# A change to a kernel

A Trainium2 kernel in raw Bass. Each change is traced through the code before it is run; then its result is given, and at the end why.

## The inputs

From the reference program:

~~~python
D_MODEL = 1024
BATCH = 1
SEQ = 1024
DEPTH = 2
DEC_BATCH = 8
DEC_SEQ = 16
PAST_LEN = 256
CHUNK = 64
Q_BLOCK = 128
HEAD_DIM = 64
FOX_HEADS = 4
FOX_DIM = FOX_HEADS * HEAD_DIM
FORGET_BIAS_INIT = 3.0
MLA_HEADS = 8
MLA_NOPE = 64
MLA_ROPE = 32
MLA_V = 64
MLA_Q_RANK = 256
MLA_KV_RANK = 128
MLA_DIM = MLA_HEADS * MLA_V
ROPE_THETA = 10000.0
SWA_HEADS = 4
SWA_KV_HEADS = 2
SWA_DIM = SWA_HEADS * HEAD_DIM
WINDOW = 128
WINDOW_CHUNKS = WINDOW // CHUNK
REL_BUCKETS = 32
REL_MAX_DIST = 128
D_MIX = FOX_DIM + MLA_DIM + SWA_DIM
D_FF = 4 * D_MODEL
SPLIT_SIZES = (FOX_DIM, FOX_DIM, FOX_DIM, FOX_HEADS,
               MLA_Q_RANK, MLA_KV_RANK, MLA_ROPE,
               SWA_DIM, SWA_KV_HEADS * HEAD_DIM, SWA_KV_HEADS * HEAD_DIM)
D_IN = sum(SPLIT_SIZES)
NEG_INF = -1e30
EPS = 1e-6
kernel_name = 'hybrid_fox_mla_swa_stream_step'
_drawn_inputs = setup_inputs
def setup_inputs(seed: int = 0) -> dict:
    key = jax.random.key(seed)
    ks = jax.random.split(key, 23)
    nrm = lambda k, shape, scale=1.0: scale * jax.random.normal(k, shape, jnp.float32)
    swa_len = min(WINDOW, PAST_LEN)
    return {
        'x_prompt': nrm(ks[0], (BATCH, SEQ, D_MODEL)),
        'x_sample': nrm(ks[1], (DEC_BATCH, DEC_SEQ, D_MODEL)),
        'cache_fox_k': nrm(ks[2], (DEPTH, DEC_BATCH, PAST_LEN, FOX_HEADS, HEAD_DIM)),
        'cache_fox_v': nrm(ks[3], (DEPTH, DEC_BATCH, PAST_LEN, FOX_HEADS, HEAD_DIM)),
        'cache_fox_logf': jax.nn.log_sigmoid(FORGET_BIAS_INIT + nrm(ks[4], (DEPTH, DEC_BATCH, PAST_LEN, FOX_HEADS))),
        'cache_mla_ckv': nrm(ks[5], (DEPTH, DEC_BATCH, PAST_LEN, MLA_KV_RANK)),
        'cache_mla_krope': nrm(ks[6], (DEPTH, DEC_BATCH, PAST_LEN, MLA_ROPE)),
        'cache_swa_k': nrm(ks[7], (DEPTH, DEC_BATCH, swa_len, SWA_KV_HEADS, HEAD_DIM)),
        'cache_swa_v': nrm(ks[8], (DEPTH, DEC_BATCH, swa_len, SWA_KV_HEADS, HEAD_DIM)),
        'w_in': nrm(ks[9], (DEPTH, D_MODEL, D_IN), D_MODEL ** -0.5),
        'b_forget': FORGET_BIAS_INIT + nrm(ks[10], (DEPTH, FOX_HEADS), 0.5),
        'g_q_a': 1.0 + nrm(ks[11], (DEPTH, MLA_Q_RANK), 0.05),
        'w_uq': nrm(ks[12], (DEPTH, MLA_Q_RANK, MLA_HEADS * (MLA_NOPE + MLA_ROPE)), MLA_Q_RANK ** -0.5),
        'g_kv_a': 1.0 + nrm(ks[13], (DEPTH, MLA_KV_RANK), 0.05),
        'w_ukv': nrm(ks[14], (DEPTH, MLA_KV_RANK, MLA_HEADS * (MLA_NOPE + MLA_V)), MLA_KV_RANK ** -0.5),
        'swa_sinks': nrm(ks[15], (DEPTH, SWA_HEADS), 0.5),
        'w_out': nrm(ks[16], (DEPTH, D_MIX, D_MODEL), D_MIX ** -0.5),
        'g_attn': 1.0 + nrm(ks[17], (DEPTH, D_MODEL), 0.05),
        'g_mlp': 1.0 + nrm(ks[18], (DEPTH, D_MODEL), 0.05),
        'w_up': nrm(ks[19], (DEPTH, D_MODEL, D_FF), D_MODEL ** -0.5),
        'w_down': nrm(ks[20], (DEPTH, D_FF, D_MODEL), D_FF ** -0.5),
        'rel_bias': nrm(ks[21], (REL_BUCKETS, SWA_HEADS), 0.5),
        'g_final': 1.0 + nrm(ks[22], (D_MODEL,), 0.05),
    }
def setup_inputs(seed=0):
    import zlib
    import numpy as np
    out = dict(_drawn_inputs(seed))
    spreads = {}
    factors = {'g_q_a': 8.0, 'swa_sinks': 38.98}
    for name, (base, spread) in spreads.items():
        noise = np.random.default_rng([zlib.crc32(name.encode()), seed]).standard_normal(out[name].shape)
        drawn = base * np.exp(spread * noise) if base else spread * noise
        out[name] = __import__('jax').numpy.asarray(drawn.astype(out[name].dtype))
    for name, factor in factors.items():
        out[name] = (out[name] * factor).astype(out[name].dtype)
    return out
~~~

## The kernel

This version passes the check below. Parts that the changes do not touch are left out, as marked.

~~~python
from contextlib import ExitStack
import concourse.bass as bass
from concourse import mybir
ALU = mybir.AluOpType
ACT = mybir.ActivationFunctionType
AX_X = mybir.AxisListType.X
F32 = mybir.dt.float32
F32R = mybir.dt.float32r
BF16 = mybir.dt.bfloat16
P = 128
D = 1024
DEPTH = 2
NPT = 8
NT = NPT + 1
# ... lines 15 to 18 left out
FOX_H, MLA_H, SWA_H = 4, 8, 4
# ... lines 20 to 47 left out
HEADS = {"fox": FOX_H, "swa": SWA_H, "mla": MLA_H}
# ... lines 49 to 67 left out
    _fox, _swa = tile_units("fox", _t), tile_units("swa", _t)
# ... lines 69 to 92 left out
GROUP_OF = {_u: g for g, us in enumerate(GROUPS) for _u in us}
# ... lines 94 to 98 left out
def scores_behind(kind, t):
    return max(u for u, unit in enumerate(UNITS) if unit[0] == kind and unit[1] == t) + 1
def group_of_chunk(ch):
    return GROUP_OF[max(u for u in ATTN if CHUNK0[u] <= ch)]
def group_ending(u):
    return GROUP_OF[u] if u in GROUP_OF and GROUPS[GROUP_OF[u]][-1] == u else None
ITEMS = [("mla", s) for s in range(STREAMS)] + [("swa", p) for p in range(4)] + [("fox", p) for p in range(4)]
KINDS = ("mla", "swa", "fox")
FIRST = {kind: ITEMS.index((kind, 0)) for kind in KINDS}
NI = len(ITEMS)
NFOX_SWA_END = max(n for n, u in UNIT_OF.items() if UNITS[u][0] != "mla") + 1
# ... lines 110 to 116 stand in the diff
    def __init__(self, sem, per_layer, before=0):
        self.sem, self.per_layer, self.before = sem, per_layer, before
    def at(self, layer, k):
        return layer * self.per_layer + (k + self.before)
class Chain:
    def __init__(self, eng, steps, layer):
        self.eng, self.steps, self.layer, self.k = eng, steps, layer, 0
    def link(self, ins):
# ... lines 125 to 129 left out
def hybrid_step(nc, a, c, o):
    (y_p, y_s, fk_p, fv_p, lf_p, ckv_p, kr_p, sk_p, sv_p, fk_s, fv_s, lf_s, ckv_s, kr_s, sk_s, sv_s) = o
    with ExitStack() as ctx:
        first = 16512
        def at(name, offset, shape, dt=F32):
            return nc.alloc_sbuf_tensor_at(name, shape, dt, offset=first + offset)
# ... lines 136 to 138 left out
        Z = HT + 2 * KC * TOK * 4
# ... lines 140 to 168 left out
        minus8 = keep("minus8", [P, FOX_H])
        b_bc = keep("b_bc", [P, FOX_H])
# ... lines 171 to 178 left out
        ffz = keep("ffz", [P, NT, FOX_H])
        ff_t = keep("ff_t", [P, NT, FOX_H])
        ff_l = keep("ff_l", [P, NT, FOX_H])
        logf = keep("logf", [P, NT, FOX_H])
        cs = keep("cs", [P, NT, 2, 16])
        NRM = Z + 41472
        LATT = NRM + 20480
        keysF = at("keysF", Z, [P, FOX_H, NPT * P])
        newF = at("newF", Z + 16384, [P, 4, P])
        Vf = at("Vf", Z + 18432, [P, NT, 256])
        keysS = at("keysS", Z + 27648, [P, 2, NPT * P])
        newS = at("newS", Z + 39936, [P, 3, P])
        hbuf = [at(f"hbuf{i}", Z + 18432 + i * 4096, [P, D]) for i in range(2)]
        g1_bc = at("g1_bc", RING + 40960, [P, D])
        zc = at("zc", NRM, [P, NT, 416])
        Vs = at("Vs", NRM + 14976, [P, NT, 128])
# ... lines 195 to 203 stand in the diff
        x = at("x", Z + 36864, [P, NT, D])
        m0_hi = at("m0_hi", Z + 28672, [P, KC, P], F32R)
        m0_lo = at("m0_lo", Z + 32768, [P, KC, P], F32R)
        mixin = [at(f"mixin{i}", Z + i * 4096, [P, D]) for i in range(4)]
        Bf = at("Bf", Z, [P, KC, 512])
        T3_lo = at("T3_lo", Z, [P, 4, 512], F32R)
        T4_lo = at("T4_lo", Z + 8192, [P, 4, 512], F32R)
        h2buf = [at(f"h2buf{i}", Z + 16384 + i * 4096, [P, D]) for i in range(2)]
# ... lines 212 to 241 left out
        nb8 = at("nb8", HT + 49152, [P, FOX_H, NPT * P])
# ... lines 243 to 246 left out
        lb = [at(f"lb{i}", RING + i * 2048, [P, FOX_H, P]) for i in range(2)]
        krt = at("krt", LATT + 8192, [P, 2, NT, 16])
# ... lines 249 to 259 left out
        queriesF = at("queriesF", Z + 35840, [P, 2, 2, 2, P])
        queriesS = at("queriesS", NRM + 8192, [P, 2, 2, 2, P])
# ... lines 262 to 268 left out
        lb8 = at("lb8", HT + 41984, [P, 2, FOX_H, NEW])
        lbs = at("lbs", HT + 42496, [P, 2, STREAMS, FOX_H, NEW])
# ... lines 271 to 275 left out
        lf_c = at("lf_c", HT + 67584, [P, STREAMS, 2, FOX_H])
# ... lines 277 to 283 left out
        qbdf = at("qbdf", NRM, [P, 2, STREAMS, FOX_H, NEW])
        qlat = at("qlat", NRM + 14976, [P, STREAMS, MLA_H, NEW])
        qbds = at("qbds", LATT + 9216, [P, STREAMS, SWA_H, NEW])
# ... lines 287 to 305 left out
            return ps[:, i * 512:(i + n) * 512]
        constA = at("constA", Z, [P, P])
        onehot = at("onehot", Z + 1024, [32, 384])
        relb = at("relb", Z + 2560, [32, SWA_H])
        relbb = at("relbb", Z + 2592, [32, SWA_H, P])
        skew = at("skew", Z + 4640, [P, SWA_H, 384])
        xs_d = nc.dram_tensor("residual_scratch", [NT, P, D], F32).ap()
        xm_d = nc.dram_tensor("residual_scratch2", [NT, P, D], F32).ap()
# ... lines 314 to 320 stand in the diff
        const_in = signal("const_in", 0)
        pro = signal("prologue_steps", 0)
        pro_tab = signal("prologue_bias_table", 0)
        pro_pool = signal("prologue_pool", 0)
        skew_out = signal("skew_out", 0)
        raw_in = [signal(f"w_raw_in{i}", 16 * PC // 2) for i in range(2)]
        hi_done = signal("w_hi_done", PC)
        lo_done = signal("w_lo_done", PC, before=2)
# ... lines 329 to 334 left out
        stg_ev = signal("stg_transposed_copied", 18)
        stg_out = [signal(f"stg_out{i}", 16 * n) for i, n in enumerate((6, 5))]
# ... lines 337 to 353 left out
        tab_ok = signal("stream_bias_table", 3)
        lb_ok = signal("lb_done", NPT)
        nb_mm = signal("nb_product", NPT)
        nb_ok = signal("nb_done", NPT)
        kv_mm = signal("kv_product", 24)
        kv_dve = signal("kv_copied_dve", 12)
        kv_act = signal("kv_copied_act", 12)
        sc_mm = signal("scores_ready", len(UNITS))
# ... lines 362 to 368 stand in the diff
        pt_dve = signal("probsT_copied_dve", (NCHUNK + 1) // 2)
        pt_act = signal("probsT_copied_act", NCHUNK // 2)
        norm_ok = signal("probs_normalised", NATTN)
        pv_mm = signal("values_product", len(GROUPS))
        o_ev = signal("heads_out_done", len(GROUPS))
        mix_out = [signal(f"mix_out{i}", 16 * NPT // 2) for i in range(2)]
        cache_in = {"mla": signal("cache_mla_in", 16 * (3 + STREAMS)), "swa": signal("cache_swa_in", 16 * 10),
                    "fox": signal("cache_fox_in", 16 * 5)}
# ... lines 377 to 402 left out
        xm_out = [signal(f"x_mid_out{i}", 16 * n) for i, n in enumerate((2, NT - 2))]
# ... lines 404 to 429 left out
        toks = [slice(t * P, (t + 1) * P) for t in range(NT)]
# ... lines 431 to 433 left out
        def out_piece(l, half, j):
            return a["w_out"][l, 2 * j * P:(2 * j + 2) * P, half * 512:(half + 1) * 512].rearrange(
# ... lines 436 to 445 left out
        def quarter(i):
            return slice(i * P, (i + 1) * P)
# ... lines 448 to 465 left out
            if name == "streams":
                return ras[:], sas_hi[:], sas_lo[:]
            k = A_SLOT[name]
            return ra[A_ROW[name]][:], sa_hi[k][:], sa_lo[k][:]
        gF_view = a["g_final"].rearrange("(o d) -> o d", o=1).broadcast_to([P, D])
        def h2bank(t):
            return bank(2 * (min(t, NT - 2) % 2), 2)
        def stg(m):
            return (stg0 if m < NT else stg3)[m % 2]
# ... lines 475 to 481 stand in the diff
            return sum(1 for n in range(m % 2, m, 2) if n < NT or n >= 2 * NT - 2)
        def kv_keys(n):
            return 2 * (n // 4) + n % 2, n // 2 % 2, slice(HD * (n % 2), HD * (n % 2) + HD)
        def copy_kv(copy, n):
            if n < 16:
                h, b, rows = kv_keys(n)
                return copy(kTm[0:HD, h, b * 512:(b + 1) * 512], bank(4 + n % 4)[rows, :])
# ... lines 489 to 500 left out
        def _(sp):
            def load(dst, src, sem):
                sp.dma_start(dst, src).then_inc(sem.sem, 16)
            for dst, src in ((relb, a["rel_bias"]), (onehot, c["onehot"]), (identF, c["ident"]), (constA, c["cmask"])):
                load(dst[:], src, const_in)
# ... lines 506 to 511 left out
            for l in range(DEPTH):
                def piece(i, src):
                    sp.wait_ge(lo_done.sem, lo_done.at(l, i - 1))
                    w = src.shape[-1] * (src.shape[1] if len(src.shape) == 3 else 1)
                    dst = raw[i % 2][:, 0:w]
                    if len(src.shape) == 3:
                        dst = dst.rearrange("p (k n) -> p k n", k=src.shape[1])
                    load(dst, src, raw_in[i % 2])
# ... lines 520 to 524 left out
                    if l == 0 and j == 1:
                        load_first((2, 3))
                if l == 0:
                    load_first(range(4, NT))
                    load(cs[:], c["cos_sin"], cs_in)
                else:
                    sp.wait_ge(dn_ev.sem, dn_ev.at(l * NS, 0))
                    for t in range(NT):
# ... lines 533 to 538 stand in the diff
                load(sink_bc[:], a["swa_sinks"][l].unsqueeze(0).broadcast_to([P, SWA_H]), small_in)
                for r in range(P // NEW):
                    h = r % SWA_H
# ... lines 542 to 553 stand in the diff
                def query_mask(t):
                    load(qTm[t % 2][QK_M:QK_X], c["mask_mla_q"][t].unsqueeze(1).broadcast_to([NPT, MLA_H, P]), qmask_in)
                query_mask(0)
                sp.wait_ge(qmask_in.sem, qmask_in.at(l, 16))
                query_mask(1)
# ... lines 559 to 565 stand in the diff
                load(sv_s[l].rearrange("s q h d -> (s q) (h d)"), Vs[:, NPT, :], prep_out)
                sp.wait_ge(kr_ok.sem, kr_ok.at(l, 1))
                load(kr_p[l, 0].rearrange("(t p) d -> p t d", p=P), zc[:, 0:NPT, 384:416], prep_out)
                load(kr_s[l].rearrange("s q d -> (s q) d"), zc[:, NPT, 384:416], prep_out)
                sp.wait_ge(lat_ok.sem, lat_ok.at(l, NT))
                load(ckv_p[l, 0].rearrange("(t p) d -> p t d", p=P), zc[:, 0:NPT, 256:384], prep_out)
                load(ckv_s[l].rearrange("s q d -> (s q) d"), zc[:, NPT, 256:384], prep_out)
# ... lines 573 to 586 stand in the diff
                sp.wait_ge(prep_out.sem, prep_out.at(l, 16 * 10))
                load_queries("swa", 0)
                for t in range(NPT - 1):
                    for kind in ("fox", "swa"):
                        sp.wait_ge(sc_mm.sem, sc_mm.at(l, scores_behind(kind, t)))
                        load_queries(kind, t + 1)
                    sp.wait_ge(o_ev.sem, o_ev.at(l, TILE_END[t]))
                    load(mix_d[t], omixT[t % 2][:].rearrange("p k n -> p (k n)"), mix_out[t % 2])
# ... lines 595 to 605 left out
                for dst, src in ((sk_c, "cache_swa_k"), (sv_c, "cache_swa_v")):
                    load(dst[:], a[src][l].rearrange("s p h d -> p s (h d)"), cache_in["swa"])
# ... lines 608 to 612 left out
                for half in range(2):
                    for h in range(SWA_H):
                        r0 = 64 * half + NEW * h
# ... lines 616 to 659 left out
                for i, name in enumerate(("11", "12")):
# ... lines 661 to 667 left out
                def store_hidden(name, s, src):
                    load(a_d[s, A_ROW[name]], src[:], a_out[name])
# ... lines 670 to 678 left out
                def store_sums(s, last):
                    T = l * NS + s
                    for i, (name, src) in enumerate((("S3", s3_end if last else s3b), ("S1", cq[1]),
                                                     ("S2", cq[0] if last else cq[2]), ("S4", s4_end if last else cq[3]))):
                        sp.wait_ge(up_s.sem, up_s.at(T, i + 1))
                        store_hidden(name, s, src)
# ... lines 685 to 772 left out
            for n, t in enumerate(LAST_TILES):
# ... lines 774 to 781 left out
        def _(pool):
# ... lines 783 to 788 left out
            for l in range(DEPTH):
                chain = Chain(pool, pool_chain, l)
                def rsqrt(dst, ms, done):
                    chain.link(nc.gpsimd.tensor_tensor(dst, ms, epsc[:, 0:dst.shape[-1]], ALU.add))
                    nc.gpsimd.tensor_tensor(dst, dst, mhalf[:, 0:dst.shape[-1]], ALU.pow).then_inc(done.sem, 1)
                def norm_row(t, ss, done):
                    pool.wait_ge(ss.sem, ss.at(l, t + 1))
                    rsqrt(rstd[:, t:t + 1], msq[:, t:t + 1], done)
# ... lines 797 to 815 left out
                for t in range(NPT):
                    if t >= 2:
                        pool.wait_ge(nb_mm.sem, nb_mm.at(l, t - 1))
                    nc.gpsimd.tensor_tensor(lb[t % 2][:], logf[:, t, :].unsqueeze(2).broadcast_to([P, FOX_H, P]),
                                            minus8[:].unsqueeze(2).broadcast_to([P, FOX_H, P]),
# ... lines 821 to 824 left out
                pool.wait_ge(cache_in["swa"].sem, cache_in["swa"].at(l, cache_in["swa"].per_layer))
# ... lines 826 to 828 left out
                for s in range(STREAMS):
                    rows = slice(64 * (s % 2), 64 * (s % 2) + 64)
                    last = nc.gpsimd.tensor_copy(tabS[rows, s // 2, 128 + NEW * s:128 + NEW * (s + 1)],
                                                 bias_rows[rows, 128:144])
# ... lines 833 to 914 left out
            for n, t in enumerate(LAST_TILES):
# ... lines 916 to 922 left out
        def _(act):
# ... lines 924 to 929 left out
            for l in range(DEPTH):
# ... lines 931 to 936 left out
                def square(t, src, scale, junk, out, done):
                    nc.scalar.activation(junk, src, ACT.Square, scale=scale, accum_out=out).then_inc(done.sem, 1)
# ... lines 939 to 954 left out
                def evac_z(n):
# ... lines 956 to 958 left out
                    if s in (0, 3):
# ... lines 960 to 973 left out
                        if s == 0 or t >= NPT - 1:
                            act.wait_ge(z_ev.sem, z_ev.at(l, n + 1))
                            k = g[:, 256:512] if s == 0 else g[:, 256:384]
                            if s == 0:
                                dst = (fk_p[l, 0, t * P:(t + 1) * P] if t < NPT else
                                       fk_s[l].rearrange("s q h d -> (s q) h d")).rearrange("p h d -> p (h d)")
                            else:
                                dst = (sk_p[l, 0] if t < NPT else
                                       sk_s[l].rearrange("s q h d -> (s q) h d")).rearrange("p h d -> p (h d)")
                            act.dma_start(dst, k).then_inc(stg_out[m % 2].sem, 16)
                    elif s == 1:
                        nc.scalar.copy(Vf[:, t, :], z[:, 0:256])
# ... lines 986 to 1008 stand in the diff
                in_hi(1)
                for t in range(NT):
                    act.wait_ge(tp1.sem, tp1.at(l, t + 1))
                    nc.scalar.copy(h_hi(t), bank(2 * (t % 2), 2).rearrange("p (k n) -> p k n", k=KC)
                                   ).then_inc(hi1.sem, 1)
                    if t == 0 and l == 0:
                        act.wait_ge(pro_tab.sem, 2)
                        nc.scalar.mul(skew[:], bank(4, 4).rearrange("p (h n) -> p h n", h=SWA_H)[:, :, 0:384],
                                      8.0).then_inc(pro.sem, 1)
                        act.wait_ge(pro.sem, 2)
                        act.dma_start(skew_h.ap(), skew[:]).then_inc(skew_out.sem, 16)
                    if t == 0:
                        in_hi(2)
                        in_hi(3)
                    if t + 2 < NT:
# ... lines 1024 to 1031 stand in the diff
                        act.wait_ge(h1.sem, h1.at(l, NT))
                        in_hi(5)
                evac_z(NT - 1)
# ... lines 1035 to 1054 stand in the diff
                                    act.wait_ge(lo1.sem, lo1.at(l, NT))
                                if tt >= 4:
                                    act.wait_ge(latss.sem, latss.at(l, 2 * (tt - 3)))
                                for e, (c0, w) in enumerate(((0, QR), (QR, KVR))):
                                    square(tt, zc[:, tt, c0:c0 + w], w ** -0.5, bank(tt % 4)[:, c0:c0 + w],
                                           lat_ms[:, tt, e:e + 1], latss)
                        if s == 3 and t == 5:
# ... lines 1062 to 1069 stand in the diff
                    if t < NPT:
                        nc.scalar.copy(kTm[64:96, 0, toks[t]], src).then_inc(kpe_ev.sem, 1)
                    else:
                        nc.scalar.copy(kpeTs[0:ROPE, :], src).then_inc(kpe_ev.sem, 1)
                def attention_step(i):
                    if i >= LAG_T and i - LAG_T < len(UNITS) and is_attn(i - LAG_T):
                        for ch, blocks in chunks_of(i - LAG_T):
                            if ch % 2:
# ... lines 1078 to 1135 left out
                for i in range(NI + 3):
# ... lines 1137 to 1139 left out
                        act.wait_ge(cache_in["fox"].sem, cache_in["fox"].at(l, cache_in["fox"].per_layer))
# ... lines 1141 to 1159 left out
                    if 1 <= i <= NI:
                        n = i - 1
                        kind = ITEMS[n][0]
                        c4 = (slice(None), n % 4, slice(0, 1))
# ... lines 1164 to 1226 left out
                def down_a_high(T, o, freed):
# ... lines 1228 to 1231 left out
                    raws, high, _ = down_a(o)
                    nc.scalar.copy(high.rearrange("p k n -> p (k n)"), raws).then_inc(a_hi.sem, 1)
# ... lines 1234 to 1348 left out
            for n, t in enumerate(LAST_TILES):
# ... lines 1350 to 1355 left out
        def _(dve):
# ... lines 1357 to 1367 left out
            for l in range(DEPTH):
                chain = Chain(dve, dve_chain, l)
                def scale_row(t, src, g, dst, rs, done):
                    dve.wait_ge(rs.sem, rs.at(l, t + 1))
                    nc.vector.scalar_tensor_tensor(dst, src, rstd[:, t:t + 1], g, ALU.mult,
                                                   ALU.mult).then_inc(done.sem, 1)
# ... lines 1374 to 1378 left out
                def hT_low(t, src, hi_sem, done):
                    dve.wait_ge(hi_sem.sem, hi_sem.at(l, t + 1))
                    nc.vector.tensor_tensor(h_lo(t), src, h_hi(t),
                                            ALU.subtract).then_inc(done.sem, 1)
                def tbank(t):
                    return bank(2 * (t % 2), 2).rearrange("p (k n) -> p k n", k=KC)
                def stg_copy(m):
                    dve.wait_ge(stg_tp.sem, stg_tp.at(l, m + 1))
# ... lines 1387 to 1399 stand in the diff
                dve.wait_ge(dn_ev.sem, dn_ev.at(l * NS, 0))
                scale_row(0, x[:, 0, :], g1_bc[:], hbuf[0][:], rs1, h1)
                lo(0, 0, 2 * SLABS_IN[0][1])
                lo(1, 1, 2 * SLABS_IN[0][1])
                scale_row(1, x[:, 1, :], g1_bc[:], hbuf[1][:], rs1, h1)
                for t in range(NT + 2):
                    if t < NT:
# ... lines 1407 to 1420 left out
                b4 = b_bc[:].unsqueeze(1).broadcast_to([P, NT, FOX_H])
# ... lines 1422 to 1438 left out
                for t in range(NT):
                    nc.vector.scalar_tensor_tensor(zc[:, t, 0:QR], zc[:, t, 0:QR], lat_rs[:, t, 0:1], gq_bc[:],
                                                   ALU.mult, ALU.mult)
                    nc.vector.scalar_tensor_tensor(zc[:, t, QR:QR + KVR], zc[:, t, QR:QR + KVR], lat_rs[:, t, 1:2],
                                                   gkv_bc[:], ALU.mult, ALU.mult).then_inc(lat_ok.sem, 1)
                    if t in (2, 5, 8):
                        if t == 5:
                            dve.wait_ge(lf_ln.sem, lf_ln.at(l, 1))
                            chain.link(nc.vector.tensor_scalar(ff_t[:], ff_t[:], 0.0, None, ALU.min))
                            nc.vector.tensor_tensor(logf[:], ff_t[:], ff_l[:], ALU.subtract).then_inc(lf_ok.sem, 1)
# ... lines 1449 to 1454 stand in the diff
                    if t < NPT:
                        dve.wait_ge(nb_mm.sem, nb_mm.at(l, t + 1))
                        src = bank(2 + t % 2).rearrange("p (h n) -> p h n", h=FOX_H)
                        if t == 0:
                            nc.vector.tensor_copy(nb8[:, :, toks[0]], src).then_inc(nb_ok.sem, 1)
                        else:
                            dve.wait_ge(nb_ok.sem, nb_ok.at(l, t))
                            carry = nb8[:, :, t * P - 1:t * P].broadcast_to([P, FOX_H, P])
                            nc.vector.tensor_tensor(nb8[:, :, toks[t]], src, carry, ALU.add).then_inc(nb_ok.sem, 1)
# ... lines 1464 to 1541 left out
                def prepare(i):
                    new = slice(NPT * P, TOK)
# ... lines 1544 to 1548 left out
                    if i == 5:
                        dve.wait_ge(cache_in["mla"].sem, cache_in["mla"].at(l, cache_in["mla"].per_layer))
                        for e in range(2):
                            nc.vector.tensor_scalar(lb8[:, e], logf[:, NPT, :].unsqueeze(2)
                                                    .broadcast_to([P, FOX_H, NEW]), -8.0, None, ALU.mult)
                            nc.vector.tensor_scalar(lbs[:, e], lf_c[:, :, e, :].unsqueeze(3)
                                                    .broadcast_to([P, STREAMS, FOX_H, NEW]), -8.0, None, ALU.mult)
                    if i in (6, 7):
                        for h in (0, 1) if i == 6 else (2, 3):
                            r, g = h % 2, h // 2
                            rows = slice(64 * r, 64 * r + 64)
                            nc.vector.tensor_copy(qbdf[rows, g, :, h, :],
                                                  newF[rows, g, :].rearrange("p (s q) -> p s q", s=STREAMS))
                            rows = slice(64 * g, 64 * g + 64)
                            last = nc.vector.tensor_copy(qbds[rows, :, h, :],
                                                         newS[rows, r, :].rearrange("p (s q) -> p s q", s=STREAMS))
# ... lines 1565 to 1570 left out
                for i in range(NI + 3):
                    prepare(i)
                    if 2 <= i < NI + 2:
                        n = i - 2
                        kind = ITEMS[n][0]
                        c4 = (slice(None), n % 4, slice(0, 1))
# ... lines 1577 to 1583 left out
                    if 1 <= i <= NI:
                        n = i - 1
                        kind, p = ITEMS[n]
                        c4 = (slice(None), n % 4, slice(0, 1))
# ... lines 1588 to 1614 left out
                def add_out(half, t):
                    n = half * NT + t
                    if half == 0:
                        dve.wait_ge(x_in[t].sem, x_in[t].at(l, 16))
                    dve.wait_ge(out_mm.sem, out_mm.at(l, n + 1))
                    part = x[:, t, half * 512:(half + 1) * 512]
                    nc.vector.tensor_tensor(part, bank(4 + n % 4), part, ALU.add).then_inc(out_ev.sem, 1)
# ... lines 1622 to 1685 left out
                def down_a_low(T, o):
                    raws, high, low = down_a(o)
                    dve.wait_ge(a_hi.sem, a_hi.at(T, o + 1))
                    nc.vector.tensor_tensor(low.rearrange("p k n -> p (k n)"), raws,
                                            high.rearrange("p k n -> p (k n)"), ALU.subtract).then_inc(a_lo.sem, 1)
                def hidden_sums_31(T, last):
                    dst = s3_end if last else s3b
                    dve.wait_ge(up_a.sem, up_a.at(T, 4))
                    dve.wait_ge(a_out["S3"].sem, a_out["S3"].at(T, 0))
                    nc.vector.tensor_tensor(dst[:], cq[0][:], cq[1][:], ALU.subtract).then_inc(up_s.sem, 1)
# ... lines 1696 to 1735 left out
                def evict(T, unit, pair, after):
                    half, t0 = ((0, 0), (0, 0), (1, 0), (1, 4), (1, 4), (1, 0), (0, 4))[unit - 1]
# ... lines 1738 to 1742 left out
                    part = x[:, t:t + 2, half * 512:(half + 1) * 512]
                    nc.vector.tensor_tensor(part, bank(b0 + 2 * pair, 2).rearrange("p (t n) -> p t n", t=2), part,
                                            ALU.add).then_inc(dn_ev.sem, 1)
                def evict_streams(T, half):
                    dve.wait_ge(dn_mm.sem, dn_mm.at(T, DN_END[f"s{half}"]))
                    part = x[:, NPT, half * 512:(half + 1) * 512]
                    nc.vector.tensor_tensor(part, bank(0), part, ALU.add).then_inc(dn_ev.sem, 1)
# ... lines 1750 to 1792 left out
        def _(pe):
# ... lines 1794 to 1798 left out
            def turned(out, src):
                return pe.transpose(out.bitcast(F32R), src, identR[:])
            def split_product(out, pairs, done):
                n = len(pairs)
                for k, (ah, al, bh, bl) in enumerate(pairs):
# ... lines 1804 to 1806 left out
                last.then_inc(done.sem, 1)
            for l in range(DEPTH):
                def transposes(out, src, h_sem, ready, done, free):
# ... lines 1810 to 1812 left out
                    for k in range(KC):
                        last = turned(out[:, k * P:(k + 1) * P], src[:, k * P:(k + 1) * P])
                    last.then_inc(done.sem, 1)
                def slot_pair(i, w, k):
                    s = slice(k * w, (k + 1) * w)
                    return w_hi[i % NSLOT][:, s], w_lo[i % NSLOT][:, s]
                def wide(t, high, low, out, i0, w, done):
                    pairs = [(high[:, k, :], low[:, k, :], *slot_pair(i0 + k // 2, w, k % 2)) for k in range(KC)]
                    if t > 0:
                        return split_product(out, pairs, done)
                    for k, (ah, al, bh, bl) in enumerate(pairs):
# ... lines 1824 to 1828 left out
                    last.then_inc(done.sem, 1)
                def tp_h1(t):
                    transposes(bank(2 * (t % 2), 2), hbuf_b[t % 2], h1, h1.at(l, t + 1), tp1, (lo1, lo1.at(l, t - 1)) if t >= 2 else None)
                def stg_transposes(m):
                    n = m if m < NT else 3 * NT + m - NT
                    pe.wait_ge(z_ev.sem, z_ev.at(l, n + 1))
                    if m >= 2:
                        pe.wait_ge(stg_ev.sem, stg_ev.at(l, m - 1))
# ... lines 1837 to 1861 left out
                for t in range(NT):
# ... lines 1863 to 1868 left out
                    if t < NPT:
# ... lines 1870 to 1872 left out
                        for h in range(FOX_H):
# ... lines 1874 to 1878 left out
                def scores(u):
# ... lines 1880 to 1885 left out
                    if kind == "q1":
                        for b in range(2):
                            for k in range(2):
                                last = pe.matmul(S[:, b * 512:b * 512 + 384], latT[:, k, toks[t]],
# ... lines 1890 to 1895 left out
                            last = turned(S[0:QK_M, hh * P:(hh + 1) * P], qtok_b[:, hh, :])
                        last.then_inc(sc_mm.sem, 1)
                        return
                    blocks = key_blocks(u)
                    k0, w = blocks[0] * P, len(blocks) * P
                    if kind == "mla" and h0 == 0:
                        pe.wait_ge(qmask_in.sem, qmask_in.at(l, 16 * (t + 1)))
                        if t == 0:
# ... lines 1904 to 1913 stand in the diff
                            qs, keys = [queriesF[:, h % 2, j, h // 2, :].bitcast(F32R) for j in range(2)], keysF[:, h, :].bitcast(F32R)
                        elif kind == "swa":
                            qs, keys = [queriesS[:, h // 2, j, h % 2, :].bitcast(F32R) for j in range(2)], keysS[:, h // 2, :].bitcast(F32R)
                        else:
                            qs, keys = [qTm[t % 2][:, h, :]], kTm[:, h, :]
                        for c0 in range(0, w, 512):
                            c1 = min(w, c0 + 512)
                            masked = kind == "fox" and c1 == w
                            out = S[:, s0:s0 + w]
                            for j, q in enumerate(qs):
                                last = pe.matmul(out[:, c0:c1], q, keys[:, k0 + c0:k0 + c1], start=(j == 0),
# ... lines 1925 to 1931 left out
                for n in range(24):
                    if n >= 4:
                        done = kv_act if n % 2 else kv_dve
                        pe.wait_ge(done.sem, done.at(l, (n - 4) // 2 + 1))
                    if n < 16:
                        h, b, rows = kv_keys(n)
                        mm = pe.matmul(bank(4 + n % 4)[rows, :], wukv[:, h, 0, :], latT[:, 2, b * 512:(b + 1) * 512],
                                       start=True, stop=True)
                    else:
                        mm = pe.matmul(bank(4 + n % 4), latT[:, 2, toks[n - 16]], wukv[:, :, 1, :],
# ... lines 1942 to 1960 left out
                def probs_transposes(u):
# ... lines 1962 to 1964 left out
                    for ch, blocks in chunks_of(u):
                        if ch >= 2:
                            done = pt_act if ch % 2 else pt_dve
                            pe.wait_ge(done.sem, done.at(l, ch // 2))
                        for i, (g, b) in enumerate(blocks):
# ... lines 1970 to 1972 left out
                def values(n):
# ... lines 1974 to 1978 left out
                    for ch, _ in chunks_of(GROUPS[n][-1])[-2:]:
                        done = pt_act if ch % 2 else pt_dve
                        pe.wait_ge(done.sem, done.at(l, ch // 2 + 1))
# ... lines 1982 to 2005 left out
                new = slice(NPT * P, TOK)
# ... lines 2007 to 2027 left out
                def stream_scores(i):
# ... lines 2029 to 2044 left out
                    if kind == "fox":
# ... lines 2046 to 2050 left out
                        for c in range(2):
                            for cached in (True, False):
                                for e in range(2):
                                    s, rows = 2 * p + e, slice(64 * e, 64 * e + 64)
                                    q = qbdf[:, c, s].rearrange("p h q -> p (h q)")
                                    if cached:
                                        add(S[rows, 0:256], q, kc[:, (e * 2 + c) * 256:(e * 2 + c + 1) * 256])
                                    else:
                                        last = add(S[rows, 256:384], q, newF[:, 2 + c, :], stop=(c == 1))
                    elif kind == "swa":
                        for cached in (True, False):
                            for e in range(2):
                                rows = slice(64 * e, 64 * e + 64)
                                q = qbds[:, 2 * p + e].rearrange("p h q -> p (h q)")
                                if cached:
                                    add(S[rows, 0:128], q, kc[:, e * P:(e + 1) * P], start=True)
                                else:
                                    last = add(S[rows, 128:256], q, newS[:, 2, :], stop=True)
# ... lines 2069 to 2085 left out
                def stream_values(i):
# ... lines 2087 to 2091 left out
                    for e in range(1 if kind == "mla" else 2):
                        s = p if kind == "mla" else 2 * p + e
                        for c in range(2 if kind == "fox" else 1):
# ... lines 2095 to 2104 left out
                            for k, v in enumerate(vs):
# ... lines 2106 to 2131 left out
                for n in range(2 * NT):
                    half, t = divmod(n, NT)
                    if n == 2:
                        pe.wait_ge(acc_ev.sem, acc_ev.at(l, 3))
                    if half == 0:
# ... lines 2137 to 2139 left out
                    wide(t, mix_hi(t), mix_lo(t), bank(4 + n % 4), PC_IN + 4 * half, 512, out_mm)
                    if half == 1 and t >= 2:
# ... lines 2142 to 2145 left out
                def up_part(T, unit, fb, inc):
# ... lines 2147 to 2150 left out
                    for k in range(4):
                        cols = slice(k * FB + fb * P, k * FB + (fb + 1) * P)
# ... lines 2153 to 2157 left out
                def stream_part(o, half, k0):
                    wh, wl = wq_hi[o % 4], wq_lo[o % 4]
                    out = bank(6)[:, half * FB:(half + 1) * FB]
                    for k in range(4):
                        cols = slice(k * FB, (k + 1) * FB)
                        pe.matmul(out, hTs_hi[:, k0 + k, :], wh[:, cols], start=half + k0 + k == 0, stop=False,
# ... lines 2164 to 2244 left out
                def stream_rows(T, half, parts):
                    for n, (o, k0) in enumerate(parts):
# ... lines 2247 to 2331 left out
def kernel(**inputs):
# ... lines 2333 to 2337 left out
    for name in _INS:
        arr = _np.ascontiguousarray(inputs[name])
        arrays[f"in_{name}_dram"] = arr
        ins[name] = nc.dram_tensor(f"in_{name}_dram", arr.shape, mybir.dt.from_np(arr.dtype), kind="ExternalInput").ap()
    for name, arr in shape_constants().items():
        arr = _np.ascontiguousarray(arr)
        arrays[f"const_{name}_dram"] = arr
        consts[name] = nc.dram_tensor(f"const_{name}_dram", arr.shape, mybir.dt.from_np(arr.dtype),
                                      kind="ExternalInput").ap()
    outs = [nc.dram_tensor(f"out_{i}_dram", shape, F32, kind="ExternalOutput").ap() for i, shape in enumerate(_OUTS)]
# ... lines 2348 to 2350 left out
~~~

## The check

Each version is built for the chip and then run in the instruction-level simulator with its race detector on. The run must end, and the outputs must be finite and agree with the reference within bounds. A version can fail by a data race, a semaphore race, a deadlock, NaN or inf, wrong values, a read of memory that it has not written, or a refusal by the build. The simulator fills memory that was never written with NaN and refuses most reads of bytes that still belong to an earlier tile.

## Change 1, to the kernel above

~~~diff
--- before.py
+++ after.py
@@ -110,7 +110,8 @@
 NSWA = sum(1 for u in ATTN if UNITS[u][0] == "swa")
 ACT_CHAIN, POOL_CHAIN = 1, 2 * NT + 1
 DVE_CHAIN = 8 + 2 * NPT + 2 * NT + (NATTN + 2 * NSWA) + (2 * NI + 4)
-SPLIT_TILES = 16 * 6 * NPT // 2
+SPLIT_TILES = 32 * NPT // 2
+KEY_LOADS = {"fox": 16 * 8, "swa": 16 * 4}
 SCALE64 = HD ** -0.5
 SCALE_M = QK_M ** -0.5
 class Signal:
@@ -195,9 +196,9 @@
         stg0 = [at(f"stg0_{i}", Z + 27648 + i * 2048, [P, 512]) for i in range(2)]
         stg3 = [at(f"stg3_{i}", RING + 32768 + i * 2048, [P, 512]) for i in range(2)]
         split_hi = {"fox": [at(f"splitF_hi{i}", Z + (31744, 16384)[i], [P, 4, P], F32R) for i in range(2)],
-                    "swa": [at(f"splitS_hi{i}", LATT + i * 3072, [P, 3, P], F32R) for i in range(2)]}
+                    "swa": [at(f"splitS_hi{i}", LATT + i * 3072, [P, 3, P], F32R) for i in range(4)]}
         split_lo = {"fox": [at(f"splitF_lo{i}", Z + (33792, 73728)[i], [P, 4, P], F32R) for i in range(2)],
-                    "swa": [at(f"splitS_lo{i}", LATT + 1536 + i * 3072, [P, 3, P], F32R) for i in range(2)]}
+                    "swa": [at(f"splitS_lo{i}", LATT + 1536 + i * 3072, [P, 3, P], F32R) for i in range(4)]}
         latT = at("latT", LATT, [P, 3, TOK])
         mixTs = at("mixTs", Z + 22528, [P, KC, P])
         qpeS = at("qpeS", LATT + 4096, [P, STREAMS, MLA_H, NEW])
@@ -314,7 +315,8 @@
         a_d = nc.dram_tensor("hidden_scratch", [NS, 7, P, 1024], F32).ap()
         as_d = nc.dram_tensor("hidden_scratch_streams", [NS, P, 512], F32).ap()
         mix_d = nc.dram_tensor("mixer_scratch", [NPT, P, D], F32).ap()
-        query_d = {kind: nc.dram_tensor(f"query_scratch_{kind}", [NPT, P, 2, 2 * P], F32).ap() for kind in ("fox", "swa")}
+        split_d = {kind: nc.dram_tensor(f"split_scratch_{kind}", [NPT, P, 2, planes, P], F32).ap()
+                   for kind, planes in (("fox", 4), ("swa", 3))}
         skew_h = nc.dram_tensor("bias_skew_scratch", [P, SWA_H, 384], F32)
         def signal(name, per_layer, before=0):
             return Signal(ctx.enter_context(nc.semaphore(name)), per_layer, before)
@@ -362,7 +364,7 @@
         sm_done = signal("probs_ready", len(UNITS))
         max_done = signal("max_done", NATTN)
         split_out = [signal(f"split_stored{i}", 2 * SPLIT_TILES) for i in range(2)]
-        queries_in = {kind: signal(f"queries_in_{kind}", 32 * NPT) for kind in ("fox", "swa")}
+        keys_in = {kind: signal(f"keys_queries_in_{kind}", KEY_LOADS[kind] + 64 * NPT) for kind in ("fox", "swa")}
         has_waited = signal("dve_has_waited", 0)
         rope_ok = signal("q_rotated", NT)
         pt_mm = signal("probs_transposed", NCHUNK)
@@ -475,7 +477,7 @@
         def x_done(l, t):
             return dn_ev.at(l * NS, ((12, 13, 15, 16)[t // 2] if t < NPT else 14) - DN_EV)
         def splits_stored(kind, t):
-            return 16 * 6 * (t // 2 + 1) + (SPLIT_TILES if kind == "swa" else 0)
+            return 32 * (t // 2 + 1) + (SPLIT_TILES if kind == "swa" else 0)
         def stg_b(m):
             return (stg0_b if m < NT else stg3_b)[m % 2]
         def stg_stores_before(m):
@@ -533,6 +535,25 @@
                         sp.wait_ge(x_in[t].sem, x_in[t].at(l, 0))
                         load(xs_d[t], x[:, t, :], xs_out)
                 x_saved = xs_d if l > 0 else x_source
+                def store_split(kind, t):
+                    sp.wait_ge(stg_ev.sem, stg_ev.at(l, (t if kind == "fox" else NT + t) + 1))
+                    i = t % len(split_hi[kind])
+                    for j, part in enumerate((split_hi[kind][i], split_lo[kind][i])):
+                        load(split_d[kind][t, :, j], part[:].bitcast(F32), split_out[t % 2])
+                def load_keys(kind, keys):
+                    for i in range(2):
+                        sp.wait_ge(split_out[i].sem, split_out[i].at(l, splits_stored(kind, NPT - 1)))
+                    for j in range(2):
+                        for r in range(2):
+                            src = split_d[kind][:, 64 * r:64 * r + 64, j]
+                            half = slice(64 * j, 64 * j + 64)
+                            if kind == "fox":
+                                for p in range(2):
+                                    load(keys[half, 2 * p + r, :].rearrange("k (t n) -> k t n", n=P),
+                                         src[:, :, 2 + p, :].rearrange("t k n -> k t n"), keys_in[kind])
+                            else:
+                                load(keys[half, r, :].rearrange("k (t n) -> k t n", n=P),
+                                     src[:, :, 2, :].rearrange("t k n -> k t n"), keys_in[kind])
                 for j in range(2):
                     piece(4 + j, in_piece(l, 1, j))
                 load(b_bc[:], a["b_forget"][l].unsqueeze(0).broadcast_to([P, FOX_H]), small_in)
@@ -542,12 +563,18 @@
                     load(sink_rows[r * NEW:(r + 1) * NEW, :],
                          a["swa_sinks"][l][h:h + 1].unsqueeze(0).broadcast_to([NEW, 1]), small_in)
                 for i in range(6, PC_IN):
+                    for t in {6: (0, 1), 7: (2, 3, 4, 5), 8: (6, 7)}.get(i, ()):
+                        store_split("fox", t)
+                    if i == 12:
+                        load_keys("fox", keysF)
                     piece(i, in_piece(l, i // 4, i % 4))
                 sp.wait_ge(z_mm.sem, z_mm.at(l, 27))
                 load(gq_bc[:], a["g_q_a"][l].unsqueeze(0).broadcast_to([P, QR]), gains_in)
                 load(gkv_bc[:], a["g_kv_a"][l].unsqueeze(0).broadcast_to([P, KVR]), gains_in)
                 load(triL[:], c["tri"][:, 0:P], gains_in)
                 load(wuq[:], a["w_uq"][l].rearrange("(k p) n -> p k n", p=P), gains_in)
+                for t in range(6):
+                    store_split("swa", t)
                 sp.wait_ge(z_mm.sem, z_mm.at(l, 36))
                 load(wukv[:].rearrange("p h e d -> p (h e d)"), a["w_ukv"][l], tables_in)
                 load(kTm[QK_M:QK_X], c["mask_mla_k"].unsqueeze(1).broadcast_to([NPT, MLA_H, NPT * P]), tables_in)
@@ -559,7 +586,17 @@
                 sp.wait_ge(skew_out.sem, 16)
                 load(bias8[:], bass.AP(skew_h, 127, [[SWA_H * 384 - 1, P], [384, SWA_H], [1, 256]]), tables_in)
                 load(band[:], c["band"], tables_in)
+                def load_queries(kind, t):
+                    dst = queriesF if kind == "fox" else queriesS
+                    for half in range(2):
+                        for r in range(2):
+                            load(dst[64 * half:64 * half + 64, r],
+                                 split_d[kind][t, 64 * r:64 * r + 64, :, 0:2, :], keys_in[kind])
                 sp.wait_ge(z_ev.sem, z_ev.at(l, 36))
+                load_queries("fox", 0)
+                store_split("swa", 6)
+                store_split("swa", 7)
+                load_keys("swa", keysS)
                 load(fv_p[l, 0].rearrange("(t p) h d -> p t (h d)", p=P), Vf[:, 0:NPT, :], prep_out)
                 load(fv_s[l].rearrange("s q h d -> (s q) (h d)"), Vf[:, NPT, :], prep_out)
                 load(sv_p[l, 0].rearrange("p h d -> p (h d)"), Vs[:, NPT - 1, :], prep_out)
@@ -573,14 +610,6 @@
                 sp.wait_ge(lf_ok.sem, lf_ok.at(l, 1))
                 load(lf_p[l, 0].rearrange("(t p) h -> p t h", p=P), logf[:, 0:NPT, :], prep_out)
                 load(lf_s[l].rearrange("s q h -> (s q) h"), logf[:, NPT, :], prep_out)
-                def load_queries(kind, t):
-                    dst = queriesF if kind == "fox" else queriesS
-                    for half in range(2):
-                        load(dst[64 * half:64 * half + 64].rearrange("p r s k n -> p r (s k n)"),
-                             query_d[kind][t].rearrange("(r p) s n -> p r (s n)", r=2), queries_in[kind])
-                for i in range(2):
-                    sp.wait_ge(split_out[i].sem, split_out[i].at(l, 2 * SPLIT_TILES))
-                load_queries("fox", 0)
                 sp.wait_ge(kpe_ev.sem, kpe_ev.at(l, NPT))
                 load(kTm[64:96, 1:MLA_H, :], kTm[64:96, 0:1, :].broadcast_to([ROPE, MLA_H - 1, NPT * P]), kpe_all)
                 sp.wait_ge(lat_ev.sem, lat_ev.at(l, NT))
@@ -986,23 +1015,6 @@
                         nc.scalar.copy(ffz[:, t, :], z[:, 256:260]).then_inc(z_ev.sem, 1)
                     else:
                         nc.scalar.copy(zc[:, t, :], z[:, 0:416]).then_inc(z_ev.sem, 1)
-                def store_split(kind, t):
-                    m = t if kind == "fox" else NT + t
-                    act.wait_ge(stg_ev.sem, stg_ev.at(l, m + 1))
-                    if kind == "swa" and t < 2:
-                        for i in range(2):
-                            act.wait_ge(split_out[i].sem, split_out[i].at(l, SPLIT_TILES))
-                    done = split_out[t % 2]
-                    for j in range(2):
-                        part = (split_hi, split_lo)[j][kind][t % 2]
-                        act.dma_start(query_d[kind][t, :, j, :], part[:, 0:2, :].rearrange("p k n -> p (k n)").bitcast(F32)
-                                      ).then_inc(done.sem, 16)
-                        for r in range(2):
-                            rows, half = slice(64 * r, 64 * r + 64), slice(64 * j, 64 * j + 64)
-                            if kind == "fox":
-                                act.dma_start(keysF[half, r:FOX_H:2, toks[t]], part[rows, 2:4, :].bitcast(F32)).then_inc(done.sem, 16)
-                            else:
-                                act.dma_start(keysS[half, r, toks[t]], part[rows, 2, :].bitcast(F32)).then_inc(done.sem, 16)
                 norm1(0)
                 norm1(1)
                 in_hi(0)
@@ -1024,8 +1036,6 @@
                         norm1(t + 2)
                     if t >= 1:
                         evac_z(t - 1)
-                    if t >= 4:
-                        store_split("fox", t - 4)
                     if t == 3:
                         in_hi(4)
                     if t == 7:
@@ -1035,20 +1045,12 @@
                 for s in range(1, 4):
                     if s == 2 and l > 0:
                         act.wait_ge(xs_out.sem, xs_out.at(l, 16 * NT))
-                    if s == 1:
-                        store_split("fox", 5)
                     in_hi(4 * s + 2)
-                    if s == 1:
-                        store_split("fox", 6)
                     in_hi(4 * s + 3)
-                    if s == 1:
-                        store_split("fox", 7)
                     for t in range(NT):
                         if s < 3 and t in (3, 5):
                             in_hi(4 * s + 4 + (t == 5))
                         evac_z(s * NT + t)
-                        if s == 3 and t >= 3:
-                            store_split("swa", t - 3)
                         if s == 3:
                             for tt in range(2 * t, min(2 * t + 2, NT)):
                                 if tt == 0:
@@ -1062,8 +1064,6 @@
                             act.wait_ge(lf_neg.sem, lf_neg.at(l, 1))
                             chain.link(nc.scalar.activation(ff_l[:], ff_l[:], ACT.Exp))
                             nc.scalar.activation(ff_l[:], ff_l[:], ACT.Ln, bias=one[:, 0:1]).then_inc(lf_ln.sem, 1)
-                store_split("swa", 6)
-                store_split("swa", 7)
                 for t in range(NT):
                     act.wait_ge(lat_ev.sem, lat_ev.at(l, t + 1))
                     src = bank(t % 2)[64:96, 384:512]
@@ -1387,13 +1387,14 @@
                     src = bank(6 + m % 2).rearrange("p (k n) -> p k n", k=4)
                     kind, t, planes, new = ("fox", m, 4, newF) if m < NT else ("swa", m - NT, 3, newS)
                     if t == NPT:
-                        for i in range(2):
-                            dve.wait_ge(split_out[i].sem, split_out[i].at(l, SPLIT_TILES * (1 if m < NT else 2)))
+                        if kind == "fox":
+                            dve.wait_ge(split_out[1].sem, split_out[1].at(l, SPLIT_TILES))
                         nc.vector.tensor_copy(new[:], src[:, 0:planes, :]).then_inc(stg_ev.sem, 1)
                         return
-                    if t >= 2:
-                        dve.wait_ge(split_out[t % 2].sem, split_out[t % 2].at(l, splits_stored(kind, t - 2)))
-                    high, low = split_hi[kind][t % 2][:], split_lo[kind][t % 2][:]
+                    buffers = len(split_hi[kind])
+                    if t >= buffers:
+                        dve.wait_ge(split_out[t % 2].sem, split_out[t % 2].at(l, splits_stored(kind, t - buffers)))
+                    high, low = split_hi[kind][t % buffers][:], split_lo[kind][t % buffers][:]
                     chain.link(nc.vector.tensor_copy(high, src[:, 0:planes, :]))
                     nc.vector.tensor_tensor(low, src[:, 0:planes, :], high, ALU.subtract).then_inc(stg_ev.sem, 1)
                 dve.wait_ge(g1_in.sem, g1_in.at(l, 16))
@@ -1449,6 +1450,9 @@
                         stg_copy(NT + 6 + t // 3)
                 for t in range(NT):
                     dve.wait_ge(lat_tp.sem, lat_tp.at(l, t + 1))
+                    if t == 0:
+                        for i in range(2):
+                            dve.wait_ge(split_out[i].sem, split_out[i].at(l, 2 * SPLIT_TILES))
                     nc.vector.tensor_copy(latT[:, :, toks[t]],
                                           bank(t % 2).rearrange("p (k n) -> p k n", k=4)[:, 0:3, :]
                                           ).then_inc(lat_ev.sem, 1)
@@ -1904,10 +1908,7 @@
                             pe.wait_ge(kpe_all.sem, kpe_all.at(l, 16))
                         pe.wait_ge(sm_done.sem, sm_done.at(l, UNITS.index(("q2", t, 0, 0)) + 1))
                     if kind != "mla" and h0 == 0:
-                        if t == 0:
-                            for i in range(2):
-                                pe.wait_ge(split_out[i].sem, split_out[i].at(l, splits_stored(kind, NPT - 1)))
-                        pe.wait_ge(queries_in[kind].sem, queries_in[kind].at(l, 32 * (t + 1)))
+                        pe.wait_ge(keys_in[kind].sem, keys_in[kind].at(l, KEY_LOADS[kind] + 64 * (t + 1)))
                     for g in range(heads):
                         h, s0 = h0 + g, score_column(kind, t, g)
                         if kind == "fox":
~~~

### Trace

**Step 1. The diff, hunk by hunk.**
- Constants: `SPLIT_TILES` goes from 384 to `32 * NPT // 2` = 128; `KEY_LOADS` is new, 128 for fox and 64 for swa.
- `split_hi`/`split_lo` for swa go from 2 buffers to 4, up to LATT + 12288.
- `query_d` becomes `split_d`, DRAM [8, 128, 2, planes, 128].
- `queries_in` becomes `keys_in`, with 64 per tile added to the key loads.
- `splits_stored` counts 32 per tile.
- SP gains `store_split`, `load_keys` and an earlier `load_queries`; the ACT versions go.
- DVE `stg_copy` uses `t % buffers` and waits for tile `t - buffers`; the wait before `new` shrinks; a wait before `latT` is added.
- PE replaces two `split_out` waits by one on `keys_in`.

**Step 2. Shapes and layout.** `split_d[kind][t, :, j]` is [128, planes, 128] and matches one split buffer. For fox keys the old code wrote planes 2:4 to heads `r:FOX_H:2`, which are r and r+2. The new code writes plane `2 + p` to head `2 * p + r`, the same heads. The destination `keys[half, 2*p+r, :]`, viewed as `k t n`, is [64, 8, 128], and so is the source. A query load has destination [64, 2, 2, 128] in the order (j, k, n), and its source `[t, 64 rows, :, 0:2, :]` has the same order. PE indexes `queriesF[:, h % 2, j, h // 2, :]`, which agrees. The bitcasts make the sources float32 like `split_d`, so no DMA cast is involved.

**Step 3. Totals of `keys_in`.** Fox keys: j 2 × r 2 × p 2 = 8 loads, 128. Swa keys: 4 loads, 64. Each `load_queries` makes 4 loads, 64. PE waits for 192 at fox t = 0, and for 128 + 512 = 640 at t = 7. Could a later query load fill an earlier wait? `load_queries(kind, t + 1)` is issued after `scores_behind(kind, t)`, whose scores follow the wait for tile t. At each wait, everything issued is also needed, so the count is exact.

**Step 4. Can SP deadlock on the fox stores?** Tiles 0 and 1 come before piece 6, tiles 2 to 5 before piece 7, tiles 6 and 7 before piece 8. Slab 0 needs pieces 0 to 3, and ACT takes `in_hi(6)` only after `evac_z(NT - 1)` of slab 0. `stg_copy(4)` waits for store 2, which SP issued earlier in the same list. `load_keys("fox")` before piece 12 waits for 128 on both semaphores, four tiles of 32 each. The exact places of the DVE fox copies are in omitted lines; the printed order shows no cycle.

**Step 5. Memory under the loads.** `newF` starts at Z + 16384, the place of `splitF_hi1`, 2048 bytes each. Parity 1 alone is awaited, to 128, and that covers tile 7, the last user. `newS` at Z + 39936 meets no swa split buffer. `keysS`, from Z + 27648 to Z + 35840, covers `splitF_hi0` and `splitF_lo0`; SP has awaited every fox store before writing it. `latT` covers all four swa buffers, and the new DVE wait for 256 on both semaphores covers their stores. `keysF` covers `skew` at Z + 4640 in layer 0; the line that orders the skew store before the old writes is not printed, so nothing is concluded there.

**Step 6. `krt` under the new buffers.** `krt` runs from LATT + 8192 for 2 × 9 × 16 × 4 = 1152 bytes, to LATT + 9344. The old swa buffers ended at LATT + 6144. `splitS_lo2` is 7680 to 9216 and `splitS_hi3` is 9216 to 10752, so both now share bytes with `krt`. Does its use overlap tiles 2, 3, 6 or 7? Its writers and readers are in omitted lines. This stays an open risk of a data race, not a finding.

**Step 7. Fox reuse of the split buffers.** There are two buffers and one semaphore per parity. `stg_copy(2)` waits for `split_out[0]` ≥ 32. SP's store of tile 2 waits for `stg_ev` of tile 2, which follows that wait. So only tile 0's two DMAs can have contributed, and 32 means both have landed. The first swa store on each semaphore comes after SP itself has waited for 128, so fox and swa increments do not mix.

**Step 8. Swa reuse, with four buffers on the same two semaphores.** Layer 0:
- `stg_copy(NT + 0)` to `stg_copy(NT + 3)` take no wait, since `t >= buffers` is false.
- SP runs `for t in range(6): store_split("swa", t)`. Each call waits only for `stg_ev`, then issues two DMAs on `split_out[t % 2]`.
- Store 0 adds up to 32 on `split_out[0]`, from 128 to 160. Store 2 adds up to 32 on the same semaphore, to 192.
- `stg_copy(NT + 4)` waits for `splits_stored("swa", 0)` = 32 × 1 + 128 = 160, then overwrites buffer 0.

Must store 0 have completed before store 2 is issued? SP makes no `split_out` wait between them. `stg_ev` of tile 2 comes from a DVE copy that waited for no store. PE's `stg_transposes` waits on `z_ev` and `stg_ev`, neither of which follows a store's completion. So both stores may be in flight, and 160 can be reached by, say, 16 from store 0 and 16 from store 2. The DMA page of the Trainium skill says that completion is not FIFO per issuing engine, and that two DMAs in flight on one semaphore can satisfy a wait meant for the first.

**Step 9. The other trips.** `stg_copy(NT + 5)` waits for 160 on `split_out[1]` with stores 1 and 3 possibly in flight: the same ambiguity. `stg_copy(NT + 6)` waits for 192 with stores 2 and 4 outstanding, and `stg_copy(NT + 7)` likewise with 3 and 5. The final waits for 256 are exact totals. The effect of an early pass is that DVE overwrites a buffer which the store is still reading.

**Step 10. Weighing.** The first fault is the wait for 160 in `stg_copy(NT + 4)`. The semaphores still go by `t % 2` while the buffers go by `t % 4`, so increments of two different stores can meet it. Whether values go wrong depends on timing, since a whole tile's work lies between the two stores, but the missing order exists on every schedule. The `krt` overlap ranks second because its lines are unseen. The forecast is a semaphore race, with a data race on the split buffers as its consequence.

Verdict before the run: it fails with a semaphore race (chance of passing: 20 in 100).

### Result

The version failed with a semaphore race.

~~~text
SemaphoreRace: DVE (I-5960) waits for semaphore $149 split_stored0 >= 160, which can be met by SP (I-387) (incremented it to 144), SP (I-388) (incremented it to 160) and also by SP (I-393) (incremented it to 176), SP (I-394) (incremented it to 192): on hardware the wait may pass after either.
~~~

## Trying a fix

Step 8 found this fault. The wait on split_stored0 for 160 is in stg_copy(NT + 4); I-387 and I-388 are store 0, and I-393 and I-394 are store 2. SP must see store t - 2 complete before issuing store t; step 9's parity-1 and 192 cases need the same order.

~~~diff
--- before.py
+++ after.py
@@ -538,4 +538,6 @@
                 def store_split(kind, t):
                     sp.wait_ge(stg_ev.sem, stg_ev.at(l, (t if kind == "fox" else NT + t) + 1))
+                    if t >= 2:
+                        sp.wait_ge(split_out[t % 2].sem, split_out[t % 2].at(l, splits_stored(kind, t - 2)))
                     i = t % len(split_hi[kind])
                     for j, part in enumerate((split_hi[kind][i], split_lo[kind][i])):
~~~

Store 2 can add to split_stored0 only after SP has seen 160, so only store 0 can meet that wait; the other three swa waits gain the same order. Fox stores already had it. No count changes, and each new wait is for a DMA that SP issued earlier, so no cycle arises. The remaining risk is the overlap of krt with splitS_lo2 and splitS_hi3, which the first message may have hidden; it keeps the chance moderate. Chance of passing: 58 in 100.

The patched version passed the check.

The run confirms the added SP wait, not run on a chip. It cures the fault: increments of store t come after the count for store t - 2 is full. It gives up the overlap of swa stores two tiles apart; the fox stores already had that order. "SP must see store t - 2 complete before issuing store t" is too strong: a semaphore for each swa buffer would also do.

## Why change 1 failed

The rule is in the message and on the Trainium skill's DMA page: two DMAs in flight on one semaphore can fill a wait meant for the first. In the kernel before, two buffers protected these lines: tile 2's copy waited for tile 0's store, and its own store waited for that copy's `stg_ev`. A chip can be harmed (not run): DVE may overwrite a buffer that SP's store is still reading.

The trace in hindsight. The trace's forecast was right, by the real cause; steps 8 and 9 decided it, and their waits recount to 160 and 192.

Step 6's `krt` overlap stands unchanged in the patched version, which passed, so the simulator found no race there; `skew` in step 5 likewise. Both doubts, and step 4 in part, rested on left-out lines.

Step 5 left one overlap unsaid: `splitS_lo3`, Z + 72704 to Z + 74240, meets `splitF_lo1` at Z + 73728. The wait for 128 on `split_out[1]` before `newF`, likely earlier on DVE than swa tile 3's copy, covers it.

To carry over. When a DMA-stored buffer ring is deepened, recheck the completion semaphores too: a wait for one store's count is sound only if no later store on that semaphore can be issued before that count is complete or that wait has passed, or if the wait takes the full count of every store in flight.
